# A change to a kernel

A Trainium2 kernel in Tile. Each change is traced through the code before it is run; then its result is given, and at the end why.

## The inputs

From the reference program:

~~~python
D_MODEL = 1024
BATCH = 1
SEQ = 256
DEPTH = 1
D_MIX = D_MODEL
HEAD_DIM = 64
NSA_HEADS = 8
NSA_KV_HEADS = 2
NSA_WIDTH = NSA_HEADS * HEAD_DIM
KV_W = NSA_KV_HEADS * HEAD_DIM
CONV_GROUPS = 8
CONV_WIDTH = D_MIX - NSA_WIDTH
CONV_K = 3
CMP_BLK = 32
CMP_STRIDE = 16
SEL_BLK = 64
SEL_TOPN = 8
WINDOW = 512
Q_BLK = 64
FORCE_SCORE = 1e4
REL_BUCKETS = 32
REL_MAX_DIST = 128
PEER_HEADS = 8
PEER_NKEYS = 128
PEER_EXPERTS = PEER_NKEYS * PEER_NKEYS
PEER_QDIM = 128
PEER_TOPK = 16
PEER_CHUNK = 128
EPS = 1e-6
IN_SIZES = (NSA_WIDTH, KV_W, KV_W, KV_W, KV_W, KV_W, KV_W, NSA_HEADS * 3,
            CONV_WIDTH, CONV_WIDTH, CONV_WIDTH)
IN_COLS = sum(IN_SIZES)
SPLIT_POINTS = tuple(int(v) for v in np.cumsum(IN_SIZES)[:-1])
ATT_HEADS = 8
ATT_HEAD_DIM = 128
ATT_WIDTH = ATT_HEADS * ATT_HEAD_DIM
MOBA_BLOCK = 256
MOBA_TOPK = 3
Q_CHUNK = 128
ROPE_THETA = 500000.0
ROPE_DIM = ATT_HEAD_DIM // 4
GDN_HEADS = 8
GDN_KDIM = 128
GDN_VDIM = 128
GDN_KWIDTH = GDN_HEADS * GDN_KDIM
def setup_inputs(seed=0):
    out = dict(first_inputs(seed))
    for name, value in second_inputs(seed + 1).items():
        if name != "x":
            out[name + "_2"] = value
    return out
def setup_inputs(seed=0):
    import zlib
    import numpy as np
    out = dict(_drawn_inputs(seed))
    spreads = {}
    factors = {'ln_ffn_g': 2.837, 'cmp_pe_k': 8.0, 'norm_attn_g': 3.153, 'norm_conv_g': 3.226}
    for name, (base, spread) in spreads.items():
        noise = np.random.default_rng([zlib.crc32(name.encode()), seed]).standard_normal(out[name].shape)
        drawn = base * np.exp(spread * noise) if base else spread * noise
        out[name] = __import__('jax').numpy.asarray(drawn.astype(out[name].dtype))
    for name, factor in factors.items():
        out[name] = (out[name] * factor).astype(out[name].dtype)
    return out
~~~

## The kernel

This version passes the check below. Parts that the changes do not touch are left out, as marked.

~~~python
import numpy as np
from contextlib import ExitStack
import concourse.bass as bass
import concourse.tile as tile
from concourse import mybir
from concourse._compat import with_exitstack
F32 = mybir.dt.float32
F32R = mybir.dt.float32r
F16 = mybir.dt.float16
I32 = mybir.dt.int32
U32 = mybir.dt.uint32
AF = mybir.ActivationFunctionType
ALU = mybir.AluOpType
AX = mybir.AxisListType
PSUM = bass.MemoryType.PSUM
EPS = 1e-6
NEG = -1e30
class Loads:
    def __init__(self, eng, pool, order, ahead, tag):
        self.eng, self.pool, self.order, self.n, self.tag = eng, pool, order, ahead, tag
        self.loaded = self.used = 0
        self.t = {}
    def fill(self):
        while self.loaded < min(self.used + self.n, len(self.order)):
            t = self.pool.tile([128, 1024], F32, tag=self.tag, name=self.tag)
            self.eng.dma_start(t, self.order[self.loaded])
            self.t[self.loaded] = t
            self.loaded += 1
    def next(self):
        self.fill()
        t = self.t.pop(self.used)
        self.used += 1
        return t
class Splits:
    def __init__(self, nc, loads, pool, ahead):
        self.nc, self.loads, self.pool, self.n = nc, loads, pool, ahead
        self.eng = nc.vector
        self.cut = self.used = 0
        self.hl = {}
        self.part = None
    def upper(self, n=3):
        if self.part is None and self.cut < min(self.used + n, len(self.loads.order)):
            t = self.loads.next()
            h = self.pool.tile([128, 1024], F32R, tag="wh", name="wh")
            self.nc.scalar.copy(h, t)
            self.part = t, h
    def fill(self, n=None):
        n = self.n if n is None else n
        while self.cut < min(self.used + n, len(self.loads.order)):
            self.upper(n)
            t, h = self.part
            l = self.pool.tile([128, 1024], F32R, tag="wl", name="wl")
            self.eng.tensor_tensor(l, t, h.bitcast(F32), op=ALU.subtract)
            self.hl[self.cut] = (h, l)
            self.cut += 1
            self.part = None
            self.loads.fill()
    def take(self, n):
        self.fill(n)
        r = [self.hl.pop(self.used + i) for i in range(n)]
        self.used += n
        return r
    def next(self):
        self.fill(1)
        r = self.hl.pop(self.used)
        self.used += 1
        self.fill()
        return r
class Robin:
    def __init__(self, width):
        self.active, self.queue, self.width = [], [], width
    def add(self, gen):
        self.queue.append(gen)
    def step(self):
        if self.queue and len(self.active) < self.width:
            self.active.append(self.queue.pop(0))
        for g in list(self.active):
            try:
                next(g)
            except StopIteration:
                self.active.remove(g)
        return bool(self.active or self.queue)
    def drain(self):
        while self.step():
            pass
# ... lines 86 to 94 left out
def tile_block(ctx, tc, a, VEC, out):
    nc = tc.nc
    V, S, P, T = nc.vector, nc.scalar, nc.gpsimd, nc.tensor
    ctx.enter_context(tc.manual_schedule())
    const = ctx.enter_context(tc.tile_pool(reuse_waits="tile", name="const", bufs=1))
    raw = ctx.enter_context(tc.tile_pool(reuse_waits="tile", name="raw", bufs=4))
    spl = ctx.enter_context(tc.tile_pool(reuse_waits="tile", name="spl", bufs=3))
    act = ctx.enter_context(tc.tile_pool(reuse_waits="tile", name="act", bufs=1))
    mmp = ctx.enter_context(tc.tile_pool(reuse_waits="tile", name="mmp", bufs=2, space=PSUM))
# ... lines 104 to 106 left out
    def vc(name, i=0, n=None):
        b, o, w = VEC[name]
        return blobs[b][:, o + i:o + i + (w - i if n is None else n)]
    cn = vc
# ... lines 111 to 114 left out
    hH = act.tile([128, 8, 256], F32R, name="hH")
    hL = act.tile([128, 8, 256], F32R, name="hL")
    modT = const.tile([128, 48], F32, name="modT")
    w1 = Loads(nc.sync, raw, [a["w1"][i] for i in range(a["w1"].shape[0])], 4, "raw")
    ws = Splits(nc, w1, spl, 2)
    ph1 = ExitStack()
    nsa = ph1.enter_context(tc.tile_pool(reuse_waits="tile", name="nsa", bufs=1))
    n2 = ph1.enter_context(tc.tile_pool(reuse_waits="tile", name="n2", bufs=2))
    mp = ExitStack()
    modp = mp.enter_context(tc.tile_pool(reuse_waits="tile", name="modp", bufs=1))
    modr = mp.enter_context(tc.tile_pool(reuse_waits="tile", name="modr", bufs=6))
# ... lines 126 to 129 left out
    w1.n = 1
    w1.fill()
    ordr = [u for k in range(8) for u in (8 + k, k)] + list(range(16, 48))
    m1 = Loads(nc.sync, modr, [a["wmod"][i] for i in ordr], 6, "mod")
    m1.fill()
    cb_ = modp.tile([128, 1024], F32, name="cb_")
    for i in range(2):
        ps = mmp.tile([128, 512], F32, tag="mm", name="cps_")
        T.matmul(ps, lhsT=ones[0:1], rhs=crow[:, 512 * i:512 * i + 512], start=True, stop=True)
        S.activation(cb_[:, 512 * i:512 * i + 512], ps, AF.Silu)
    def rstd_bc(parts, n, name, pool=n2):
        ps = mmp.tile([128, 256], F32, tag="mm", name="ss")
# ... lines 142 to 144 left out
        S.activation(r, ps, AF.Sqrt, bias=epst, scale=1.0 / n)
        V.reciprocal(r, r)
        return r
    def mod_col():
        if m1.used == 48:
            return
        u = ordr[m1.used]
        t = m1.next()
        V.tensor_tensor_reduce(t, t, cb_, 1.0, 0.0, ALU.mult, ALU.add, modT[:, u:u + 1])
        m1.fill()
# ... lines 155 to 161 left out
    cw1 = nsa.tile([128, 2, 32, 64], F32, name="cw1")
    bias = nsa.tile([128, 8, 256], F32, name="bias")
    S.activation(sq, xT, AF.Square)
    V.tensor_scalar(b1p, vc("bmod", 8, 8), 1.0, None, op0=ALU.add)
    rs = rstd_bc([sq[:, k] for k in range(8)], 1024, "rs")
    for k in range(8):
        P.tensor_tensor(xr[:, k], xT[:, k], rs, op=ALU.mult)
    ws.eng = P
    for k in range(8):
        mod_col()
        V.tensor_scalar(A1[:, k:k + 1], modT[:, 8 + k:9 + k], b1p[:, k:k + 1], vc("lnmix", k, 1), op0=ALU.add, op1=ALU.mult)
        mod_col()
        V.tensor_tensor(modT[:, k:k + 1], modT[:, k:k + 1], vc("bmod", k, 1), op=ALU.add)
        t = n2.tile([128, 256], F32, tag="aff", name="aff")
# ... lines 176 to 187 stand in the diff
                f()
    def unit_T(parts=None):
        H, L = ws.next()
        ps = mmp.tile([128, 256], F32, tag="mm", name="pj")
        split3(nc, ps, [((H[:, 128 * k:128 * k + 128], L[:, 128 * k:128 * k + 128]), x) for k, x in enumerate(parts or h_parts)], half_way)
        return ps
    def units_T(outs, parts):
        hl = ws.take(len(outs))
        for k, (xh, xl) in enumerate(parts):
            for ps, (H, L) in zip(outs, hl):
                wh, wl = H[:, 128 * k:128 * k + 128], L[:, 128 * k:128 * k + 128]
                T.matmul(ps, lhsT=wh, rhs=xh, start=(k == 0), stop=False)
                T.matmul(ps, lhsT=wh, rhs=xl, start=False, stop=False)
                T.matmul(ps, lhsT=wl, rhs=xh, start=False, stop=(k == 7))
    h_parts = [(hH[:, k], hL[:, k]) for k in range(8)]
    kcT = nsa.tile([128, 2, 256], F32, name="kcT")
    kall = nsa.tile([128, 528], F32, name="kall")
    V.memset(kall, 0.0)
    qT = nsa.tile([128, 4, 256], F32, name="qT")
    vN = nsa.tile([128, 2, 256], F32, name="vN")
    gT = nsa.tile([24, 256], F32, name="gT")
    gN = nsa.tile([128, 2, 24], F32, name="gN")
    zc = nsa.tile([128, 4, 258], F32, name="zc")
    V.memset(zc, 0.0)
    oc = nsa.tile([128, 4, 256], F32, name="oc")
# ... lines 213 to 226 stand in the diff
            for tt in range(2):
                s = slice(128 * tt, 128 * tt + 128)
                for kk in range(4):
                    k = 4 * u + kk
                    cs = slice(256 * kk, 256 * kk + 256)
# ... lines 232 to 249 stand in the diff
            yield
            V.tensor_tensor(zc[:, i, 2:258], unit_T(), ccs, op=ALU.mult)
            yield
            y = n2.tile([128, 256], F32, tag="y", name="y")
            w = lambda j: vc("convw", 3 * i + j, 1)
            V.tensor_scalar(y, zc[:, i, 2:258], w(2), None, op0=ALU.mult)
            V.scalar_tensor_tensor(y, zc[:, i, 1:257], w(1), y, ALU.mult, ALU.add)
            V.scalar_tensor_tensor(y, zc[:, i, 0:256], w(0), y, ALU.mult, ALU.add)
            V.tensor_tensor(oc[:, i], unit_T(), y, op=ALU.mult)
            yield
    kcmp = kall[:, 512:528]
    PcT = nsa.tile([128, 2, 128], F32, name="PcT")
    Vbd = nsa.tile([128, 4, 128], F32, name="Vbd")
    vrep = nsa.tile([16, 128], F32, name="vrep")
    V.memset(vrep, 0.0)
    def compress():
        for i, (w2, pe) in enumerate((("wk2", "pek"), ("wv2", "pev"))):
            blk = n2.tile([128, 32, 15], F32, tag="blk", name="blk")
            src = kcT[:, i]
            win = bass.AP(tensor=src.tensor, offset=src.offset, ap=[src.ap[0], [1, 32], [16, 15]])
            V.tensor_tensor(blk, win, vc(pe).unsqueeze(2).to_broadcast([128, 32, 15]), op=ALU.add)
            yield
            ps = [px.tile([128, 16], F32, tag=t, name="cps") for t in ("t", "o")]
            for l in range(32):
                for g in range(2):
                    T.matmul(ps[g][64 * g:64 * g + 64, 0:15], lhsT=cw1[64 * g:64 * g + 64, i, l], rhs=blk[64 * g:64 * g + 64, l],
# ... lines 276 to 278 left out
            gl = n2.tile([128, 16], F32, tag="gl", name="gl")
# ... lines 280 to 282 left out
            if i == 0:
                p2 = px.tile([128, 16], F32, tag="t", name="cp2")
                T.matmul(p2[:, 0:15], lhsT=vc(w2), rhs=gl[:, 0:15], start=True, stop=True)
                yield
                V.tensor_copy(kcmp[:, 0:15], p2[:, 0:15])
            else:
                p2 = px.tile([16, 128], F32, tag="t", name="cp3")
                T.matmul(p2[0:15], lhsT=gl[:, 0:15], rhs=vc(w2), start=True, stop=True)
                yield
                V.tensor_copy(vrep[0:15], p2[0:15])
                p3 = px.tile([128, 128], F32, tag="t", name="cp4")
                T.matmul(p3, lhsT=cn("rep")[0:16], rhs=vrep, start=True, stop=True)
                yield
                V.tensor_tensor(Vbd, cn("hm").rearrange("p (m c) -> p m c", m=4), p3.unsqueeze(1).to_broadcast([128, 4, 128]), op=ALU.mult)
    def cmp_attn():
        for tt in range(2):
            ps = [px.tile([128, 4, 16], F32, tag="t", name="sc") for _ in range(2)]
            for h in range(8):
                p0 = 64 * (h // 4)
                T.matmul(ps[h // 4][:, h % 4], lhsT=qT[p0:p0 + 64, h % 4, 128 * tt:128 * tt + 128], rhs=kcmp[p0:p0 + 64],
                         start=True, stop=True)
            yield
            e = n2.tile([128, 8, 16], F32, tag="ce", name="ce")
            m = n2.tile([128, 8, 1], F32, tag="cm", name="cm")
            for g in range(2):
                V.tensor_tensor(e[:, 4 * g:4 * g + 4], ps[g], vc("cbias", 128 * tt + 64 * g, 64).rearrange("p (h n) -> p h n", h=4), op=ALU.add)
            V.tensor_reduce(m, e, axis=AX.X, op=ALU.max)
            V.tensor_tensor(e, e, m.to_broadcast([128, 8, 16]), op=ALU.subtract)
            S.activation(e, e, AF.Exp)
            yield
            V.tensor_reduce(m, e, axis=AX.X, op=ALU.add)
            V.reciprocal(m, m)
            V.scalar_tensor_tensor(m, gN[:, tt].rearrange("p (h b) -> p h b", b=3)[:, :, 0:1], cn("rowm")[:, tt:tt + 1], m, ALU.mult, ALU.mult)
            V.tensor_tensor(e, e, m.to_broadcast([128, 8, 16]), op=ALU.mult)
            pt = px.tile([128, 128], F32, tag="t", name="ct")
            T.transpose(pt, e.rearrange("p h n -> p (h n)"), cn("ident"))
            yield
            S.copy(PcT[:, tt], pt)
    ops = {}
    def head(h):
        m, g = h % 4, h // 4
        p0 = 64 * g
        s1 = px.tile([128, 512], F32, tag="s1", name="s1", bufs=1)
        s0 = px.tile([128, 256], F32, tag="s0", name="s0", bufs=1)
        ks = kall[p0:p0 + 64, 0:512]
        T.matmul(s1, lhsT=qT[p0:p0 + 64, m, 128:256], rhs=ks, start=True, stop=True)
        T.matmul(s0, lhsT=qT[p0:p0 + 64, m, 0:128], rhs=ks.rearrange("p (b k) -> p b k", b=2)[:, :, 0:128], start=True, stop=True)
        yield
        e1 = n2.tile([128, 2, 256], F32, tag="e1", name="e1")
        e0 = n2.tile([128, 2, 128], F32, tag="e0", name="e0")
        mx = n2.tile([128, 4], F32, tag="mx", name="mx")
        sm = n2.tile([128, 4], F32, tag="sm", name="sm")
        for b in range(2):
            V.tensor_tensor_reduce(e0[:, b], s0[:, 128 * b:128 * b + 128], bias[:, h, 128:256], 1.0, NEG, ALU.add, ALU.max, mx[:, b:b + 1])
            V.tensor_tensor_reduce(e1[:, b], s1[:, 256 * b:256 * b + 256], bias[:, h], 1.0, NEG, ALU.add, ALU.max, mx[:, 2 + b:3 + b])
        V.tensor_scalar(mx, mx, -1.0, None, op0=ALU.mult)
        yield
        for b in range(2):
            S.activation(e0[:, b], e0[:, b], AF.Exp, bias=mx[:, b:b + 1], accum_out=sm[:, b:b + 1])
            S.activation(e1[:, b], e1[:, b], AF.Exp, bias=mx[:, 2 + b:3 + b], accum_out=sm[:, 2 + b:3 + b])
        yield
        V.reciprocal(sm, sm)
        V.tensor_tensor(sm.rearrange("p (t b) -> p t b", t=2), sm.rearrange("p (t b) -> p t b", t=2), gN[:, :, 3 * h + 1:3 * h + 3], op=ALU.mult)
# ... lines 346 to 349 left out
        t0 = px.tile([128, 2, 256], F32, tag="t", name="t0")
        t1 = px.tile([128, 2, 128], F32, tag="t", name="t1")
        for b in range(2):
            T.transpose(t0[:, b, 0:128], e0[:, b], cn("ident"))
            T.transpose(t0[:, b, 128:256], e1[:, b, 0:128], cn("ident"))
            T.transpose(t1[:, b], e1[:, b, 128:256], cn("ident"))
        yield
        p0t = n2.tile([128, 2, 256], F32, tag="p0", name="p0t")
        p1t = n2.tile([128, 2, 128], F32, tag="p1", name="p1t")
        S.copy(p0t, t0)
        V.tensor_copy(p1t, t1)
        yield
        if g == 0:
            ops[m] = px.tile([128, 256], F32, tag="o", name="ops")
            T.matmul(ops[m], lhsT=Vbd[:, m], rhs=PcT.rearrange("p t k -> p (t k)"), start=True, stop=False, skip_group_check=True)
        o = ops[m]
        for b in range(2):
            vs = lambda kt: vN[:, kt, 128 * b + 64 * g:128 * b + 64 * g + 64]
            last = (b == 1 and g == 1)
            T.matmul(o[p0:p0 + 64], lhsT=vs(0), rhs=p0t[:, b], start=False, stop=False, skip_group_check=True)
            T.matmul(o[p0:p0 + 64, 128:256], lhsT=vs(1), rhs=p1t[:, b], start=False, stop=last, skip_group_check=True)
        yield
        if g == 1:
            S.copy(oa[:, m], ops.pop(m))
    mix = {}
    heads_done = []
# ... lines 376 to 384 stand in the diff
        S.activation(dum, epst, AF.Sqrt)
        sqm = n2.tile([128, 4, 256], F32, tag="sqm", name="sqm", bufs=1)
        S.activation(sqm, oa, AF.Square)
        yield
        ps = px.tile([128, 256], F32, tag="t", name="ss")
        for k in range(4):
            T.matmul(ps, lhsT=ones, rhs=sqm[:, k], start=(k == 0), stop=(k == 3))
        yield
        r = n2.tile([128, 256], F32, tag="rs", name="rs")
        S.activation(r, ps, AF.Sqrt, bias=epst, scale=1.0 / 512)
        yield
        V.reciprocal(r, r)
        ahl = nsa.tile([128, 2, 4, 256], F32R, tag="xr", name="ahl")
        for k in range(4):
            t = n2.tile([128, 256], F32, tag="aff", name="aff")
            V.scalar_tensor_tensor(t, oa[:, k], vc("nmix", k, 1), r, ALU.mult, ALU.mult)
            S.copy(ahl[:, 0, k], t)
            P.tensor_tensor(ahl[:, 1, k], t, ahl[:, 0, k].bitcast(F32), op=ALU.subtract)
            mix[k] = ahl[:, 0, k], ahl[:, 1, k]
# ... lines 404 to 434 stand in the diff
    V.tensor_tensor(modT[:, 16:40], modT[:, 16:40], vc("bmod", 16, 24), op=ALU.add)
    V.scalar_tensor_tensor(A2, modT[:, 32:40], 1.0, vc("lnffn"), ALU.add, ALU.mult)
    ps = px.tile([128, 256], F32, tag="s1", name="ss", bufs=1)
    for i in range(4):
# ... lines 439 to 462 stand in the diff
    T.matmul(ss2, lhsT=ones, rhs=sq2[:, 7], start=False, stop=True)
    rs2 = n2.tile([128, 256], F32, tag="rs", name="rs2")
    S.activation(rs2, ss2, AF.Sqrt, bias=epst, scale=1.0 / 1024)
    V.reciprocal(rs2, rs2)
    prev = None
    for k in range(9):
        if k < 8:
            t = n2.tile([128, 256], F32, tag="aff", name="aff")
            V.scalar_tensor_tensor(t, xT[:, k], A2[:, k:k + 1], rs2, ALU.mult, ALU.mult)
            S.activation(hH[:, k], t, AF.Identity, bias=modT[:, 24 + k:25 + k])
        if prev is not None:
            V.scalar_tensor_tensor(hL[:, k - 1], prev, modT[:, 23 + k:24 + k], hH[:, k - 1].bitcast(F32), ALU.add, ALU.subtract)
        prev = t
    q2 = [mmp.tile([128, 256], F32, tag="mm", name="pj") for _ in range(2)]
    units_T(q2, h_parts)
# ... lines 478 to 489 left out
    actp = pe_.enter_context(tc.tile_pool(reuse_waits="tile", name="actp", bufs=NA + 1))
# ... lines 491 to 493 left out
    gps = pe_.enter_context(tc.tile_pool(reuse_waits="tile", name="gps", bufs=2, space=PSUM))
# ... lines 495 to 498 left out
    V.tensor_copy(iota2, cn("iota").unsqueeze(2).to_broadcast([128, 128, 2]))
# ... lines 500 to 503 left out
    pk = [actp.tile([128, 2, 128], F32, tag="act", name="pk") for _ in range(4)]
    qp = [actp.tile([128, 256], F32, tag="act", name="qp") for _ in range(8)]
    for i in range(4):
        nc.sync.dma_start(pk[i], a["pk"][:, 256 * i:256 * i + 256].rearrange("p (h k) -> p h k", h=2))
    pu = [a["pu"][j] for j in range(NK)]
    pv = [a["pv"][j] for j in range(NK)]
    seq = []
    for half in range(2):
        j0 = half * HALF
        ahead = NA if half else HALF
        seq += [("u", j0 + j) for j in range(ahead)]
        seq.append(("g", half))
        for j in range(HALF):
            seq.append(("v", j0 + j))
            if ahead + j < HALF:
                seq.append(("u", j0 + ahead + j))
    ul = Loads(nc.sync, raw, [pu[j] if k == "u" else pv[j] for k, j in seq if k != "g"], 4, "raw")
# ... lines 521 to 529 stand in the diff
        for p in range(2):
            for hh in range(2):
                ps = rps.tile([128, 4, 128], F32, tag=f"sc{p}{hh}", name="rsc")
                for h4 in range(4):
                    h = 4 * hh + h4
                    T.matmul(ps[:, h4], lhsT=qp[h][64 * p:64 * p + 64, ts_], rhs=pk[h // 2][64 * p:64 * p + 64, h % 2], start=True, stop=True)
                    scs[tt, h, p] = ps[:, h4]
    def top16(chains, n):
        wks = [rp2.tile([128, n], F32, tag="wk", name="wk") for _ in chains]
        for (s, v, x) in chains:
            V.max(v[:, 0:8], s)
        for (s, v, x) in chains:
            V.max_index(x[:, 0:8], v[:, 0:8], s)
# ... lines 543 to 548 left out
    def routing(tt):
# ... lines 550 to 578 left out
        V.tensor_tensor(gt, tv, tv[:, :, 0:1].to_broadcast([128, 8, 16]), op=ALU.subtract)
# ... lines 580 to 582 left out
        for h in range(8):
            eq = rp2.tile([128, 16, NC], F32, tag="eq", name="eq")
            V.tensor_tensor(eq, cn("iota")[:, 0:NC].unsqueeze(1).to_broadcast([128, 16, NC]),
                            txf[:, h].unsqueeze(2).to_broadcast([128, 16, NC]), op=ALU.is_equal)
            P.tensor_tensor(eq, eq, ce[:, h].unsqueeze(1).to_broadcast([128, 16, NC]), op=ALU.mult)
            if h == 0:
                S.activation(gt, gt, AF.Exp)
            eqs.append(eq)
            yield 0.9, 1.85
            if h:
                V.tensor_reduce(ev[:, h - 1], eqs.pop(0), axis=AX.X, op=ALU.add)
                yield 0.9, 0.0
        V.tensor_reduce(sm, gt, axis=AX.X, op=ALU.add)
        V.reciprocal(sm, sm)
        V.tensor_tensor(gt, gt, sm.to_broadcast([128, 8, 16]), op=ALU.mult)
        yield 0.6, 0.0
        V.tensor_reduce(ev[:, 7], eqs.pop(0), axis=AX.X, op=ALU.add)
# ... lines 600 to 602 left out
        pg = gps.tile([128, 128], F32, tag="g", name="pg")
        T.transpose(pe, ev.rearrange("p h k -> p (h k)"), cn("ident"))
        T.transpose(pg, gt.rearrange("p h k -> p (h k)"), cn("ident"))
# ... lines 606 to 613 left out
        V.tensor_scalar(r1, pg, GS, None, op0=ALU.mult)
        V.tensor_copy(gB[:, 0, ts_], r1)
        V.tensor_tensor(gB[:, 1, ts_], r1, gB[:, 0, ts_], op=ALU.subtract)
        yield 1.0, 0.0
    def gates(half, tt):
        built = made = None
        for b in range(18):
            if made is not None:
                S.activation(G[:, :, made[1]:made[1] + 8], made[0].rearrange("p t j -> p j t"), AF.Copy, scale=1.0 / GS)
# ... lines 623 to 643 left out
    def aux0():
        scores(0)
        yield 0.1, 0.0
        for tt in range(2):
            yield from routing(tt)
            yield from gates(0, tt)
    def aux1():
        for tt in range(2):
            yield from gates(1, tt)
# ... lines 653 to 657 left out
    def parts(j):
# ... lines 659 to 661 left out
        S.copy(wh, w)
        V.tensor_tensor(wl, w, wh.bitcast(F32), op=ALU.subtract)
# ... lines 664 to 666 left out
    def run_aux():
        while state["aux"] is not None and clk["dve"] < clk["pe"] + SLACK:
# ... lines 669 to 681 left out
    def pick():
        now = clk["pe"]
        if state["aux"] is not None and max(clk["pool"], now) + 2.35 <= now + AHEAD:
            clk["pool"] = max(clk["pool"], now) + 2.35
            return P
# ... lines 687 to 689 left out
    for kind, j in seq:
        if kind == "u":
            us.eng = pick()
            H, L = us.next()
            ps = mmp.tile([128, 256], F32, tag="mm", name="au")
            split3(nc, ps, [((H[:, 128 * k:128 * k + 128], L[:, 128 * k:128 * k + 128]), x) for k, x in enumerate(h_parts)], mid_aux)
# ... lines 696 to 705 left out
        elif kind == "g":
            for _ in state["aux"] or ():
# ... lines 708 to 714 left out
        else:
            us.eng = V
# ... lines 717 to 728 left out
            H, L = us.next()
            first, last = j == 0, j == NK - 1
            for k in range(8):
                o = po[k // 2][:, k % 2]
                ks = slice(128 * k, 128 * k + 128)
                T.matmul(o, lhsT=H[:, ks], rhs=wh, start=(first and k % 2 == 0), stop=False, skip_group_check=True)
                T.matmul(o, lhsT=H[:, ks], rhs=wl, start=False, stop=False, skip_group_check=True)
                T.matmul(o, lhsT=L[:, ks], rhs=wh, start=False, stop=last, skip_group_check=True)
# ... lines 737 to 750 left out
    ws = Splits(nc, w2l, spl, 2)
    ws.fill()
    wpre = b2.tile([128, 8], F32, name="wpre")
    V.tensor_tensor(wpre, vc("lnfin"), vc("pre2"), op=ALU.mult)
    V.tensor_scalar(vc("convw2"), vc("convw2"), 0.5, None, op0=ALU.mult)
# ... lines 756 to 758 left out
    sA = mmp.tile([128, 256], F32, tag="mm", name="sA")
    sB = mmp.tile([128, 256], F32, tag="mm", name="sB")
    for k in range(8):
# ... lines 762 to 764 left out
        S.activation(q2, xT[:, k], AF.Square, scale=vc("lnfin", k, 1))
        S.activation(q1, xT[:, k], AF.Square)
        T.matmul(sB, lhsT=ones, rhs=q2, start=(k == 0), stop=(k == 7))
        T.matmul(sA, lhsT=ones, rhs=q1, start=(k == 0), stop=(k == 7))
    ou.close()
    qs = ctx.enter_context(tc.tile_pool(reuse_waits="tile", name="qs", bufs=2, space=PSUM))
# ... lines 771 to 773 left out
    V.tensor_tensor(r12, r12, sB, op=ALU.add)
    S.activation(r12, r12, AF.Sqrt, scale=1.0 / 1024)
    S.activation(r1, sA, AF.Sqrt, bias=epst, scale=1.0 / 1024)
    S.activation(dum, epst, AF.Tanh)
    V.reciprocal(r12, r12)
    recip1 = lambda: V.reciprocal(r1, r1)
    for k in range(8):
        t = nmp.tile([128, 256], F32, tag="aff", name="aff")
        V.scalar_tensor_tensor(t, xT[:, k], wpre[:, k:k + 1], r12, ALU.mult, ALU.mult)
        S.copy(hH[:, k], t)
        (P if k % 3 == 2 else V).tensor_tensor(hL[:, k], t, hH[:, k].bitcast(F32), op=ALU.subtract)
# ... lines 785 to 802 left out
    for i, r0 in enumerate((0, 32, 64)):
        P.tensor_copy(sel[:, 8 * i:8 * i + 8], cn("ident")[:, r0:r0 + 8].unsqueeze(2).to_broadcast([128, 8, 128]))
# ... lines 805 to 813 left out
    V.tensor_copy(bT, unit_T()[0:64])
    def decay():
        S.activation(x_, bT[0:8], AF.Identity, bias=vc("adt", 1, 1)[0:8])
        S.activation(u_, x_, AF.Abs)
        S.activation(u_, u_, AF.Exp, scale=-1.0)
        yield
        S.activation(bT[32:64], bT[32:64], AF.Tanh, scale=0.5)
        S.activation(ea, vc("adt", 0, 1)[0:8], AF.Exp)
        yield
        V.tensor_scalar(bT[32:64], bT[32:64], 0.5, 0.5, op0=ALU.mult, op1=ALU.add)
        V.tensor_scalar(z_, u_, 2.0, None, op0=ALU.add)
# ... lines 825 to 827 left out
        V.tensor_tensor(z_, z_, u_, op=ALU.mult)
        V.tensor_tensor(z2, z_, z_, op=ALU.mult)
# ... lines 830 to 836 left out
        V.tensor_scalar(x_, x_, 0.0, None, op0=ALU.max)
# ... lines 838 to 841 left out
        for tt in range(2):
# ... lines 843 to 845 left out
    def conv_unit(ch):
        ps = unit_T()
        w = lambda j: vc("convw2", 4 * ch + j, 1)
        y = w3.tile([128, 256], F32, tag="y", name="y", bufs=3)
        S.activation(y, ps, AF.Copy, scale=w(3))
# ... lines 851 to 853 left out
        ws.upper()
        return y
    late = []
    def silu(dst, y):
        th = w3.tile([128, 256], F32, tag="th", name="th")
        S.activation(th, y, AF.Tanh)
        V.scalar_tensor_tensor(dst, th, 1.0, y, ALU.add, ALU.mult)
    def sum_sq(h, i, z):
        q1 = w3.tile([128, 256], F32, tag="q1", name="q1", bufs=3)
        S.activation(q1, kq[h][:, i], AF.Square)
        late.append(lambda: T.matmul(ssq, lhsT=vc(z, 8 - h, 128), rhs=q1, start=(h == 0 and i == 0), stop=(h == 7 and i == 1)))
    rr_ = sp.tile([128, 256], F32, name="rr_")
    def key_rows():
        S.activation(rr_, ssq, AF.Sqrt, bias=epst)
# ... lines 868 to 871 left out
        S.copy(RH, R)
        V.tensor_tensor(RL, R, RH.bitcast(F32), op=ALU.subtract)
        yield
        yield
        for tt in range(2):
            s = slice(128 * tt, 128 * tt + 128)
            pt = qs.tile([128, 192], F32, tag="c", name="pt2")
            T.transpose(pt[:, 0:128], R[:, s], cn("ident"))
            T.transpose(pt[:, 128:160], bT[32:64, s], cn("ident")[32:64, 32:64])
            V.tensor_copy(RC[:, tt], pt[:, 0:128])
            V.tensor_copy(bC[:, tt], pt[:, 128:160])
        yield
    def gdn_head(h):
        gb = qs.tile([128, 256], F32, tag="a", name="gb")
        rb = qs.tile([128, 2, 256], F32, tag="b", name="rb")
        s1 = qs.tile([128, 2, 128], F32, tag="a", name="gs1")
# ... lines 888 to 891 left out
        T.matmul(s1, lhsT=kq[h][:, 0, 128:256], rhs=kq[h][:, :, 128:256], start=True, stop=True)
        T.matmul(s0, lhsT=kq[h][:, 0, 0:128], rhs=kq[h], start=True, stop=True)
# ... lines 894 to 906 left out
        for c, src, tt in ((0, s0[:, :, 0:128], 0), (1, s1, 1), (2, s0[:, :, 128:256], 0)):
# ... lines 908 to 911 left out
    def v_head(h, vt):
        pt = qs.tile([128, 2, 128], F32, tag="a", name="vt")
        for tt in range(2):
# ... lines 915 to 924 left out
    def invert():
# ... lines 926 to 935 left out
        for _ in range(4):
# ... lines 937 to 950 left out
        for _ in range(4):
            yield
        def blocks(l, q):
            cl = iv["w"].tile([128, 2, 2, 128], F32, tag="cl", name="cl")
            for i in range(2):
                P.tensor_tensor(cl[:, i], MA[:, 2 * q + i, 0, 0:256].rearrange("p (t d) -> p t d", t=2),
                                vc("lv", 128 * l, 128).unsqueeze(1).to_broadcast([128, 2, 128]), op=ALU.mult)
            return cl
        nxt = blocks(0, 0)
        for l in range(3):
            for q in range(4):
# ... lines 962 to 970 left out
                S.copy(xs, px_)
# ... lines 972 to 976 left out
                if l < 2:
# ... lines 978 to 981 left out
                    V.tensor_tensor(Tm[:, hs], Tm[:, hs], pt_, op=ALU.subtract)
                V.tensor_tensor(Um[:, hs], Um[:, hs], pu_, op=ALU.subtract)
                yield
    def gdn_out(h):
        uu = iv["w"].tile([128, 2, 128], F32, tag="uu", name="uu", bufs=3)
        p1 = qs.tile([128, 128], F32, tag="a", name="p1")
        T.matmul(p1, lhsT=Um[:, h, 0], rhs=bv[:, h, 0], start=True, stop=True)
        yield
        S.copy(uu[:, 0], p1)
        yield
        p2 = qs.tile([128, 128], F32, tag="b", name="p2")
        T.matmul(p2, lhsT=MA[:, h, 0, 256:384], rhs=uu[:, 0], start=True, stop=True)
        yield
        V.tensor_tensor(bv[:, h, 1], bv[:, h, 1], p2, op=ALU.subtract)
        yield
        p3 = qs.tile([128, 128], F32, tag="a", name="p3")
        T.matmul(p3, lhsT=Um[:, h, 1], rhs=bv[:, h, 1], start=True, stop=True)
        yield
        S.copy(uu[:, 1], p3)
# ... lines 1001 to 1006 left out
        S.copy(bv[:, h], po_)
        for tt in range(2):
# ... lines 1009 to 1011 left out
    def norm_b(h):
        if h == 0:
            S.activation(gss, gss, AF.Sqrt, bias=epst, scale=1.0 / 128)
            S.activation(dum, epst, AF.Tanh)
            V.reciprocal(gss, gss)
        for tt in range(2):
            V.tensor_scalar(bv[:, h, tt], bv[:, h, tt], gss[:, 2 * h + tt:2 * h + tt + 1], None, op0=ALU.mult)
        yield
        pt = qs.tile([128, 256], F32, tag="c", name="gt2")
        for tt in range(2):
            T.transpose(pt[:, 128 * tt:128 * tt + 128], bv[:, h, tt], cn("ident"))
        yield
        V.scalar_tensor_tensor(zb[:, h], pt, vc("gnw"), zb[:, h], ALU.mult, ALU.mult)
        yield
        yield from two_part((hH, hL), zb, [h])
    def rope():
        prev = None
        for g in range(4):
            for x in (qa, ka):
# ... lines 1031 to 1033 left out
                for t, o in ((xs_, 0), (sw, 256)):
                    P.tensor_tensor(t, t, vc("rope", o, 256)[0:32].unsqueeze(1).to_broadcast([32, 2, 256]), op=ALU.mult)
                if prev is not None:
                    V.tensor_tensor(prev[0], prev[0], prev[1], op=ALU.add)
                    if x is qa:
                        roped.append(g - 1)
                prev = (xs_, sw)
                yield
        V.tensor_tensor(prev[0], prev[0], prev[1], op=ALU.add)
        roped.append(3)
# ... lines 1044 to 1046 left out
    def att_head(h):
        while len(roped) <= h // 2:
# ... lines 1049 to 1055 left out
        V.tensor_tensor_reduce(e[:, 0:128], s[:, 0:128], cn("mq"), 1.0, NEG, ALU.add, ALU.max, mx[:, 0:1])
        V.tensor_tensor(e[:, 256:384], s[:, 256:384], cn("mq"), op=ALU.add)
        V.tensor_copy(e[:, 128:256], s[:, 128:256])
        V.tensor_reduce(mx[:, 1:2], e[:, 128:384], axis=AX.X, op=ALU.max)
        V.tensor_scalar(mx[:, 0:2], mx[:, 0:2], -sc2, None, op0=ALU.mult)
        yield
        S.activation(e[:, 0:128], e[:, 0:128], AF.Exp, bias=mx[:, 0:1], scale=sc2, accum_out=mx[:, 2:3])
        S.activation(e[:, 128:384], e[:, 128:384], AF.Exp, bias=mx[:, 1:2], scale=sc2, accum_out=mx[:, 3:4])
# ... lines 1064 to 1068 left out
        pt = qs.tile([128, 384], F32, tag="c", name="ap")
        for i in range(3):
            T.transpose(pt[:, 128 * i:128 * i + 128], e[:, 128 * i:128 * i + 128], cn("ident"))
        yield
        pT = iv["a"].tile([128, 384], F32, tag="apT", name="apT")
        S.copy(pT, pt)
        yield
        while len(gated_) <= h:
            yield
        o = qs.tile([128, 256], F32, tag="c", name="ao")
        T.matmul(o, lhsT=va[:, 0, 128 * h:128 * h + 128], rhs=pT[:, 0:256], start=True, stop=False)
# ... lines 1080 to 1082 left out
    def two_part(dst, src, hs):
        for h in hs:
            S.activation(dst[0][:, h], src[:, h], AF.Copy, scale=0.5)
            V.scalar_tensor_tensor(dst[1][:, h], src[:, h], 0.5, dst[0][:, h].bitcast(F32), ALU.mult, ALU.subtract)
            yield
    def silu_gate(z):
        ps = unit_T()
        t = w3.tile([128, 256], F32, tag="th", name="th")
        S.activation(t, ps, AF.Tanh, scale=0.5)
        V.scalar_tensor_tensor(z, t, 1.0, ps, ALU.add, ALU.mult)
        ws.upper()
    gd, at, misc = Robin(1), Robin(1), Robin(1)
    pace = [(0, 0, 0), (1, 1, 1)]
    def slot(i=1):
        for r, n in zip((gd, at, misc), pace[i]):
            for _ in range(n):
                r.step()
    hooks.append(lambda: slot(0))
    marks.clear()
    marks.add(4)
# ... lines 1103 to 1105 left out
    for n in range(18):
        if n < 16:
            h, i = n // 2, n % 2
            ws.eng = V if n % 3 == 2 or n < 4 else P
            y = conv_unit(8 * (1 - i) + h)
        else:
            S.copy(qa[:, n - 16], unit_T())
# ... lines 1113 to 1123 left out
    misc.drain()
    P.memset(TU, 0.0)
    for h in range(2, 8):
        S.copy(qa[:, h], unit_T())
        ws.upper()
# ... lines 1129 to 1137 left out
    for h in range(8):
        S.copy(ka[:, h], unit_T())
        ws.upper()
        slot()
    gd.drain()
# ... lines 1143 to 1146 left out
    ws.eng = V
    for n in range(2):
        ps = [mmp.tile([128, 512], F32, tag="mm", name="pva") for _ in range(2)]
        for u in range(4):
            H, L = ws.next()
            for tt in range(2):
                s = slice(128 * tt, 128 * tt + 128)
                for kk in range(2):
                    k = 2 * u + kk
                    cs = slice(512 * kk, 512 * kk + 512)
                    T.matmul(ps[tt], lhsT=hH[:, k, s], rhs=H[:, cs], start=(k == 0), stop=False)
                    T.matmul(ps[tt], lhsT=hH[:, k, s], rhs=L[:, cs], start=False, stop=False)
                    T.matmul(ps[tt], lhsT=hL[:, k, s], rhs=H[:, cs], start=False, stop=(k == 7))
                if tt == 0:
                    half_way(4)
            ws.upper()
            slot()
        for tt in range(2):
            S.copy(va[:, tt, 512 * n:512 * n + 512], ps[tt])
    at.width = 3
# ... lines 1167 to 1185 left out
    for h in range(8):
        silu_gate(za[:, h])
        gated_.append(h)
# ... lines 1189 to 1192 left out
    at.drain()
    gd.drain()
# ... lines 1195 to 1198 left out
    at.width = 1
    at.add(two_part((aH, aL), za, range(8)))
    gd.width = 3
    for h in range(8):
        gd.add(gdn_out(h))
    def first_out():
        for k in range(8):
            V.scalar_tensor_tensor(xT[:, k], xT[:, k], vc("lnfin", k, 1), r1, ALU.mult, ALU.mult)
# ... lines 1207 to 1209 left out
    for g in (ga_, gb_):
        for h in range(8):
            S.activation(g[:, h], unit_T(), AF.Tanh, scale=0.5)
            ws.upper()
            slot()
    at.drain()
    gd.drain()
    def branch(xh, xl):
        H, L = ws.next()
        ps = mmp.tile([128, 256], F32, tag="mm", name="br")
        split3(nc, ps, [((H[:, 128 * k:128 * k + 128], L[:, 128 * k:128 * k + 128]), (xh[:, k], xl[:, k])) for k in range(8)], half_way)
        return ps
    gd.width = 2
# ... lines 1223 to 1225 left out
    for k in range(8):
        V.scalar_tensor_tensor(ga_[:, k], ga_[:, k], 1.0, branch(aH, aL), ALU.add, ALU.mult)
        ws.upper()
        slot()
    gd.drain()
# ... lines 1231 to 1233 left out
    def transposed():
        for k in range(8):
            pt = qs.tile([128, 2, 128], F32, tag="c", name="xt")
            for tt in range(2):
                T.transpose(pt[:, tt], xT[:, k, 128 * tt:128 * tt + 128], cn("ident"))
            yield
            S.copy(x3n[:, :, 128 * k:128 * k + 128], pt)
# ... lines 1241 to 1247 left out
    for k in range(8):
        t = w3.tile([128, 256], F32, tag="y", name="ob", bufs=3)
        V.scalar_tensor_tensor(t, gb_[:, k], 1.0, branch(hH, hL), ALU.add, ALU.mult)
        V.tensor_tensor(t, t, ga_[:, k], op=ALU.add)
        ws.upper()
        S.activation(mH[:, k], t, AF.Copy, scale=0.5)
        V.scalar_tensor_tensor(mL[:, k], t, 0.5, mH[:, k].bitcast(F32), ALU.mult, ALU.subtract)
        slot()
    at.drain()
# ... lines 1257 to 1260 left out
    for n in range(2):
        pf = [qs.tile([128, 512], F32, tag="ab"[n], name="pf") for _ in range(2)]
        ns = slice(512 * n, 512 * n + 512)
        for u in range(4):
            H, L = ws.next()
# ... lines 1266 to 1273 left out
        for tt in range(2):
# ... lines 1275 to 1278 left out
    for tt in range(2):
        r = rf[:, tt:tt + 1]
        V.tensor_tensor(r, st[:, tt, 0:1], st[:, tt, 1:2], op=ALU.add)
        S.activation(r, r, AF.Sqrt, bias=epst, scale=1.0 / 1024)
# ... lines 1283 to 1287 left out
def _t_unit(w, cols):
    k = w.shape[0] // 128
    n = len(cols)
    u = w[:, cols].reshape(k, 128, n).transpose(1, 0, 2)
    if n < 128:
        u = np.concatenate([u, np.zeros((128, k, 128 - n), w.dtype)], axis=2)
    return u.reshape(128, k * 128)
def _n_units(w, c0, n):
    k = w.shape[0] // 128
    per = 1024 // n
    u = w[:, c0:c0 + n].reshape(k // per, per, 128, n).transpose(0, 2, 1, 3)
    return [u[i].reshape(128, 1024) for i in range(k // per)]
# ... lines 1300 to 1307 left out
def _vec(blob, parts):
    off = 0
    for name, a in parts:
        VEC[name] = (blob, off, a.shape[1])
        off += a.shape[1]
    return np.concatenate([a.astype(np.float32, copy=False) for _, a in parts], axis=1)
def layout(inp):
    g = {k: np.asarray(v) for k, v in inp.items()}
    f32 = np.float32
    L = {}
    x = g["x"][0]
    L["xT"] = x.T.reshape(8, 128, 256).transpose(1, 0, 2).reshape(128, 2048)
    L["c"] = g["c"]
    L["wmod"] = g["w_mod"][0].T.reshape(48, 128, 1024)
# ... lines 1322 to 1333 stand in the diff
    wo = g["w_out"][0]
    perm = np.concatenate([np.concatenate([r(64 * m, 64 * m + 64), r(64 * (m + 4), 64 * (m + 4) + 64)]) for m in range(4)]
                          + [r(512, 1024)])
    wo = wo[perm]
    units += [_t_unit(wo, r(128 * i, 128 * i + 128)) for i in range(8)]
    wq = g["peer_wq"][0]
    units += [_t_unit(wq, r(128 * i, 128 * i + 128)) for i in range(8)]
    L["w1"] = np.stack(units)
    u = g["peer_u"][0].reshape(128, 128, 8, 128)
    L["pu"] = u.transpose(1, 3, 2, 0).reshape(128, 128, 1024)
    L["pv"] = g["peer_v"][0].reshape(128, 128, 1024).transpose(1, 0, 2)
    w2 = g["w_in_2"][0]
    bd2 = np.zeros((1024, 128), f32)
    bd2[:, 0:8] = w2[:, 8200:8208]
    bd2[:, 32:40] = w2[:, 8192:8200]
    units = [_t_unit(bd2, r(128))]
    def tu(base, i):
        return _t_unit(w2, r(base + 128 * i, base + 128 * i + 128))
    for i in range(8):
        units += [tu(5120, i), tu(4096, i)]
    for base in (0, 1024):
        units += [tu(base, i) for i in range(8)]
    units += _n_units(w2, 2048, 512) + _n_units(w2, 2560, 512)
    for base in (6144, 3072, 7168, 8208, 9232):
        units += [tu(base, i) for i in range(8)]
    for n in ("w_branch_a_2", "w_branch_b_2"):
        units += [_t_unit(g[n][0], r(128 * i, 128 * i + 128)) for i in range(8)]
    units += _n_units(g["w_out_2"][0], 0, 512) + _n_units(g["w_out_2"][0], 512, 512)
    L["w2"] = np.stack(units)
# ... lines 1363 to 1365 left out
    def cw1(a):
        t = a.reshape(32, 64, 64).transpose(1, 0, 2).reshape(64, 2048)
        return np.concatenate([t, t], axis=0)
    L["cw1"] = np.stack([cw1(g["cmp_wk1"][0]), cw1(g["cmp_wv1"][0])])
# ... lines 1370 to 1372 left out
    def pe(a):
        return np.concatenate([a.T, a.T], axis=0)
# ... lines 1375 to 1379 left out
    L["rbias"] = rb.reshape(128, 2048)
# ... lines 1381 to 1386 left out
    pg = np.concatenate([g["norm_attn_g"][0][perm[:512]], g["norm_conv_g"][0]])
    parts = [
        ("bmod", _col(g["b_mod"][0])), ("lnmix", _col(g["ln_mix_g"][0])), ("lnffn", _col(g["ln_ffn_g"][0])),
        ("nmix", _col(pg)), ("convw", g["conv_w"][0][:, 0].reshape(3, 4, 128).transpose(2, 1, 0).reshape(128, 12)),
# ... lines 1391 to 1402 left out
    parts.append(("adt", al))
    con = [("ident", np.eye(128, dtype=f32)), ("iota", np.broadcast_to(np.arange(128, dtype=f32), (128, 128)))]
# ... lines 1405 to 1408 left out
    for mm in range(4):
        for gg in range(2):
            hm[:, mm, gg] = (hn // 16 == mm + 4 * gg)[:, None]
# ... lines 1412 to 1429 left out
    rope[0:32, 0:256] = np.concatenate([cos, cos])
    rope[0:32, 256:512] = np.concatenate([-sin, sin])
    L["blk2"] = _vec("blk2", [("mk", mk), ("mq", mq), ("zk", zk), ("zq", zq), ("lv", np.concatenate(lv, axis=1)), ("rope", rope)])
    return {k: np.ascontiguousarray(v) for k, v in L.items()}
def kernel(**inputs):
    import concourse.bacc as _bacc
    from concourse.bass_utils import run_bass_kernel_spmd as _run
# ... lines 1437 to 1444 left out
~~~

## The check

Each version is built for the chip and then run in the instruction-level simulator with its race detector on. The run must end, and the outputs must be finite and agree with the reference within bounds. A version can fail by a data race, a semaphore race, a deadlock, NaN or inf, wrong values, a read of memory that it has not written, or a refusal by the build. The simulator fills memory that was never written with NaN and refuses most reads of bytes that still belong to an earlier tile. Tile gives a tile its slot at its first write; tiles of one tag take their slots in the order in which the code first writes them, while other ready work may be reordered; a deadlock over slots is found when the kernel is built. The race detector takes semaphore waits and drains, with what follows from them, as order. Queue order serves between TensorE's matmuls and transposes, except in the row-tile case below; on another engine it does not order a compute instruction's write after an earlier compute instruction's read, whatever the distance. It also counts as data races, when nothing orders them, two engines on one PSUM bank and 32-partition quadrant, reads included; two matmuls from different row tiles of one tiling mode into one bank and quadrant; and two Pool instructions in which different Q7 cores both read or both write the same 16 partitions, the cores being counted from each operand's start partition. A wait on an engine's compute instruction covers its earlier compute instructions. Most reads of SBUF or PSUM bytes last written under another tensor's name are refused, padding included.

## Change 1, to the kernel above

~~~diff
--- before.py
+++ after.py
@@ -176,12 +176,12 @@
         V.tensor_scalar(t, xr[:, k], A1[:, k:k + 1], modT[:, k:k + 1], op0=ALU.mult, op1=ALU.add)
         S.copy(hH[:, k], t)
         (V if k == 7 else P).tensor_tensor(hL[:, k], t, hH[:, k].bitcast(F32), op=ALU.subtract)
-        if k in (1, 3):
-            w1.n += 1
-            ws.fill(w1.n)
+        if k == 3:
+            w1.n = 2
+            ws.fill(2)
     w1.n = 4
     ws.eng = P
-    hooks, marks = [], {2, 4, 6}
+    hooks, marks = [], {3, 7}
     def half_way(i):
         if i in marks:
             for f in hooks:
@@ -213,14 +213,24 @@
     oa = nsa.tile([128, 4, 256], F32, name="oa")
     px = ph1.enter_context(tc.tile_pool(reuse_waits="tile", name="px", bufs=2, space=PSUM))
     def proj():
-        o3 = [mmp.tile([128, 256], F32, tag="mm", name="pj") for _ in range(2)] + [px.tile([128, 256], F32, tag="o", name="pj")]
-        units_T(o3, h_parts)
+        o2 = [mmp.tile([128, 256], F32, tag="mm", name="pj") for _ in range(2)]
+        units_T(o2, h_parts)
         for i in range(2):
-            S.copy(kcT[:, i], o3[i])
-        S.copy(kall[:, 0:256], o3[2])
-        yield "kc"
-        S.copy(kall[:, 256:512], unit_T())
-        yield
+            S.copy(kcT[:, i], o2[i])
+        yield
+        S.activation(gT, unit_T()[0:24], AF.Tanh, scale=0.5)
+        yield
+        for m in range(4):
+            S.activation(qT[:, m], unit_T(), AF.Copy, scale=0.125)
+            if m == 0:
+                for tt in range(2):
+                    pt = px.tile([128, 24], F32, tag="s1", name="pg", bufs=1)
+                    T.transpose(pt, gT[:, 128 * tt:128 * tt + 128], cn("ident")[0:24, 0:24])
+                    V.tensor_scalar(gN[:, tt], pt, 0.5, 0.5, op0=ALU.mult, op1=ALU.add)
+            yield
+        for i in range(2):
+            S.copy(kall[:, 256 * i:256 * i + 256], unit_T())
+            yield
         ps = [px.tile([128, 256], F32, tag=t, name="pv", bufs=1) for t in ("s1", "s0")]
         for u in range(2):
             H, L = ws.next()
@@ -232,18 +242,11 @@
                     T.matmul(ps[tt], lhsT=hH[:, k, s], rhs=H[:, cs], start=(k == 0), stop=False)
                     T.matmul(ps[tt], lhsT=hH[:, k, s], rhs=L[:, cs], start=False, stop=False)
                     T.matmul(ps[tt], lhsT=hL[:, k, s], rhs=H[:, cs], start=False, stop=(k == 7))
-            yield
-        for tt in range(2):
-            S.copy(vN[:, tt], ps[tt])
-        S.activation(gT, unit_T()[0:24], AF.Tanh, scale=0.5)
-        yield
-        for tt in range(2):
-            pt = px.tile([128, 24], F32, tag="t", name="pg")
-            T.transpose(pt, gT[:, 128 * tt:128 * tt + 128], cn("ident")[0:24, 0:24])
-            V.tensor_scalar(gN[:, tt], pt, 0.5, 0.5, op0=ALU.mult, op1=ALU.add)
-        for m in range(4):
-            S.activation(qT[:, m], unit_T(), AF.Copy, scale=0.125)
-            yield "q" if m == 3 else None
+                half_way(3 + 4 * tt)
+            if u == 1:
+                for tt in range(2):
+                    S.copy(vN[:, tt], ps[tt])
+            yield
         for i in range(4):
             ccs = n2.tile([128, 256], F32, tag="cc", name="cc")
             S.copy(ccs, unit_T())
@@ -376,9 +379,6 @@
     def counted(g):
         yield from g
         heads_done.append(1)
-    def then_wide(g):
-        yield from g
-        rr.width = 3
     def norm_attn():
         while len(heads_done) < 8:
             yield
@@ -404,31 +404,32 @@
             yield
     dum = const.tile([128, 1], F32, name="dum")
     rr = Robin(1)
-    hooks.append(rr.step)
-    n = 0
-    for tag in proj():
-        n += 1
+    def beside():
+        rr.step()
+        if units[0] > 1 and m1.used < min(40, 16 + 2 * units[0]):
+            mod_col()
+    units = [0]
+    hooks.append(beside)
+    for _ in proj():
+        units[0] += 1
+        n = units[0]
         if n == 1:
             nc.sync.dma_start(nsav, a["nsav"])
-        if n in (2, 4):
-            nc.sync.dma_start(cw1[:, n // 2 - 1], a["cw1"][n // 2 - 1])
-        if n == 3:
+            for i in range(2):
+                nc.sync.dma_start(cw1[:, i], a["cw1"][i])
+            nc.sync.dma_start(bias, a["rbias"])
             rr.add(compress())
-        if n == 6:
-            nc.sync.dma_start(bias, a["rbias"])
-        if tag == "q":
-            rr.add(then_wide(cmp_attn()))
+            rr.add(cmp_attn())
+        if n == 10:
+            rr.drain()
+            rr.width = 3
             for m in range(4):
                 rr.add(counted(head(m)))
                 rr.add(counted(head(m + 4)))
             rr.add(norm_attn())
-        if n > 7:
-            mod_col()
-            mod_col()
-    rr.drain()
+    while len(heads_done) < 8:
+        rr.step()
     hooks.clear()
-    while m1.used < 40:
-        mod_col()
     sqc = n2.tile([128, 4, 256], F32, tag="sqm", name="sqc", bufs=1)
     for i in range(4):
         S.activation(sqc[:, i], oc[:, i], AF.Square)
@@ -439,24 +440,25 @@
         T.matmul(ps, lhsT=ones, rhs=sqc[:, i], start=(i == 0), stop=(i == 3))
     r = n2.tile([128, 256], F32, tag="rs", name="rs")
     S.activation(r, ps, AF.Sqrt, bias=epst, scale=1.0 / 512)
+    rr.drain()
     V.reciprocal(r, r)
     for k in range(4, 8):
         t = n2.tile([128, 256], F32, tag="aff", name="aff")
         V.scalar_tensor_tensor(t, oc[:, k - 4], vc("nmix", k, 1), r, ALU.mult, ALU.mult)
         S.copy(hH[:, k], t)
-        P.tensor_tensor(hL[:, k], t, hH[:, k].bitcast(F32), op=ALU.subtract)
+        V.tensor_tensor(hL[:, k], t, hH[:, k].bitcast(F32), op=ALU.subtract)
         mix[k] = hH[:, k], hL[:, k]
     sq2 = nsa.tile([128, 8, 256], F32, tag="sq", name="sq2")
     ss2 = px.tile([128, 256], F32, tag="s0", name="ss2", bufs=1)
     mixed = [mix[k] for k in range(8)]
-    o3 = [mmp.tile([128, 256], F32, tag="mm", name="pj") for _ in range(2)] + [px.tile([128, 256], F32, tag="o", name="pj")]
-    units_T(o3, mixed)
+    o2 = [mmp.tile([128, 256], F32, tag="mm", name="pj") for _ in range(2)]
+    units_T(o2, mixed)
     for k in range(8):
-        ps = o3[k] if k < 3 else unit_T(mixed)
+        ps = o2[k] if k < 2 else unit_T(mixed)
         V.scalar_tensor_tensor(xT[:, k], ps, modT[:, 16 + k:17 + k], xT[:, k], ALU.mult, ALU.add)
         S.activation(sq2[:, k], xT[:, k], AF.Square)
-        if k > 2:
-            for i in {3: range(3)}.get(k, [k - 1]):
+        if k > 1:
+            for i in {2: range(2)}.get(k, [k - 1]):
                 T.matmul(ss2, lhsT=ones, rhs=sq2[:, i], start=(i == 0), stop=False)
         mod_col()
     V.tensor_tensor(modT[:, 40:48], modT[:, 40:48], vc("bmod", 40, 8), op=ALU.add)
@@ -521,9 +523,14 @@
     us = Splits(nc, ul, spl, 2)
     for h in range(2):
         S.copy(qp[h], q2[h])
+    us.eng = V
     for h in range(2, 8):
-        S.copy(qp[h], unit_T())
-    ul.fill()
+        if h == 7:
+            us.fill(1)
+        ps = unit_T()
+        if h == 7:
+            us.fill(2)
+        S.copy(qp[h], ps)
     scs = {}
     def scores(tt):
         ts_ = slice(128 * tt, 128 * tt + 128)
@@ -1322,12 +1329,13 @@
     w = g["w_in"][0]
     r = np.arange
     o = dict(q=0, kc=512, vc=640, ks=768, vs=896, kw=1024, vw=1152, gt=1280, cb=1304, cc=1816, ch=2328)
-    units = [_t_unit(w, r(o[n], o[n] + 128)) for n in ("kc", "vc", "ks", "kw")]
-    vsvw = np.concatenate([w[:, o["vs"]:o["vs"] + 128], w[:, o["vw"]:o["vw"] + 128]], axis=1)
-    units += _n_units(vsvw, 0, 256)
+    units = [_t_unit(w, r(o[n], o[n] + 128)) for n in ("kc", "vc")]
     units.append(_t_unit(w, r(o["gt"], o["gt"] + 24)))
     for m in range(4):
         units.append(_t_unit(w, np.concatenate([r(64 * m, 64 * m + 64), r(64 * (m + 4), 64 * (m + 4) + 64)])))
+    units += [_t_unit(w, r(o[n], o[n] + 128)) for n in ("ks", "kw")]
+    vsvw = np.concatenate([w[:, o["vs"]:o["vs"] + 128], w[:, o["vw"]:o["vw"] + 128]], axis=1)
+    units += _n_units(vsvw, 0, 256)
     for i in range(4):
         for n in ("cc", "ch", "cb"):
             units.append(_t_unit(w, r(o[n] + 128 * i, o[n] + 128 * i + 128)))
~~~

### Trace

1. The hunks in order.
 - Affine loop: one `ws.fill(2)` at k=3, and marks {3,7} (tags raw, wh, wl).
 - `proj`: two-way `units_T`, then gT, q, ks/kw, v. Tag "s1" now holds `pg`, and `half_way` is called inside the v loop.
 - `then_wide` is removed.
 - Driver: hook `beside`, `rr.drain()` at n=10, then `while len(heads_done) < 8`. The early full drain and the `mod_col` top-up go.
 - Tail: `rr.drain()` moves below the `sqc` norm, hL moves to V, and the w_out block goes two-way.
 - PEER queries: `us.fill(1)` and `us.fill(2)` around h=7.
 - Layout: the order of the w1 units.

2. Does the split prefetch hold? At k=3, `w1.n = 2` and `ws.fill(2)` cuts two pairs in spl (3 slots). `take(2)` uses exactly those two. The third wh and wl come after the matmuls that read the first pair are emitted. This closes.

3. Does the layout match the reads? Layout order: kc, vc, gt, q0..q3, ks, kw, v (2 units), then cc/ch/cb. `proj` takes 2, then gT, four q, two kall, two `ws.next()` and twelve conv units. They agree. The yields are 1, 2, 3-6, 7-8, 9-10, then 11-22.

4. PSUM banks: mm 2, t 2, o 2, s1 1, s0 1, which is 8. `pg` takes s1 twice, each read by V before the next transpose. `pv` follows in s1 and s0, and is copied to vN before n=10, when heads may start. This closes.

5. Can `cmp_attn` start before qT[:, 3] is written? `compress` is added at n=1. The gT unit gives steps 1-2 and the q units give 3-10, so qT[:, 3] is written after step 10. `compress` shows two yields at i=0 (`blk`, `p2`) and three at i=1. Lines 276-278 and 280-282 are left out. A yield after the matmuls and one after gl would give 9 in all, the stop on step 10 and `cmp_attn` at step 11. A periodic yield in the l loop would make it later still. Nothing printed shows an early start, but the margin rests on unseen lines. gN is written after q0.

6. Is modT complete? 16 columns exist after the affine loop. The cap is 16+2·units and each unit from units[0]=2 calls the hook twice. After the unit run at units[0]=m, `used` is 16+2(m-1), so 40 is reached at m=13, before the last unit at 21. This needs `split3`, whose body is left out, to call the hook at index 7. The last eight columns come in the w_out loop: 48. On that reading it closes.

7. Where does `norm_attn` stand when the while loop ends? `head` has printed yields after the score matmuls, the negation of mx, the exps, the transposes, the p0t/p1t copies and the o matmuls: six. Lines 346-349 stand between the gN multiply and the transposes. They must scale e0 and e1, and every other handover between engines here is marked by a yield, so seven yields and eight `next` calls is the likely reading.

8. Run `Robin` with width 3, one add per step.
 - head 1: steps 1-8; head 2: 2-9; head 3: 3-10.
 - head 4: 9-16; head 5: 10-17; head 6: 11-18.
 - head 7: 17-24; head 8: 18-25; `norm_attn` is active from step 19.
 Units 11 to 22 offer 12·2 = 24 steps. So at the end of `proj` seven heads are done, and the while loop makes step 25. In it head 8 ends first and appends. `norm_attn`, later in the same list, leaves its loop, writes `sqm` and stops at its first yield. Its `T.matmul(ps, lhsT=ones, rhs=sqm[:, k]...)` is not emitted yet. If the hook missed index 7, fewer steps would be offered and the while loop would stop at the same point.

9. What follows in program order? `sqc = n2.tile(..., tag="sqm", name="sqc", bufs=1)` shares the only slot with `sqm`. `S.activation(sqc[:, i], oc[:, i], AF.Square)` is its first write and needs `sqm` released. The release needs the four TensorE matmuls that read `sqm`. Those are emitted only by the moved `rr.drain()`, after `T.matmul(ps, lhsT=ones, rhs=sqc[:, i]...)`. The kernel uses `manual_schedule()`, taken here to keep each engine's program order. Then PE waits at the sqc matmul for ACT, and ACT waits at the sqc write for the sqm matmul behind it on PE. That is a cycle. The Trainium skill's PSUM page says that MATMULs start and complete in program order, so the chip does not lift the later one forward.

10. Could this be avoided? With only six yields per head the last head ends at step 22. Step 23 would emit the sqm matmuls before `sqc`, and no cycle would remain. The old code drained `rr` before `sqc`, which emitted every reader of `sqm` first.

11. Remaining places. For hL on V, the V subtract waits for the S copy of hH. In the w_out block, `o2` uses both mm slots. k=0 and k=1 are read in order before `unit_T` takes a slot for k=2, and the `sq2` matmuls cover 0,1 at k=2, then k-1, then 7 at the end. `us.fill(1)` holds unit 7 plus one pair, and `us.fill(2)` comes after unit 7's matmuls: three wh slots at most. All close.

12. The slot cycle between `sqm` and `sqc` is met when the kernel is built, before any value is compared. It rests on one yield in lines 346-349 and on program order per engine. The early-start question in step 5 is weaker. The forecast is a deadlock.

Verdict before the run: it deadlocks (chance of passing: 27 in 100).

### Result

The version deadlocked.

~~~text
DeadlockException: Deadlock detected!
Tile mod_1756 (needed by I-1757, InstDMACopy from kernel.py::26) is waiting for a slot of tag 'mod' (without tag= or offset=, a tile's tag is its name) of pool 'modr' (bufs=6); all of that tag's slots are held by mod_1014, mod_1059, mod_1092, mod_1134, mod_1157, mod_980.
Tile sqc_1645 (needed by I-1646, InstActivation from kernel.py::435) is waiting for a slot of tag 'sqm' of pool 'n2' (bufs=1); all of that tag's slots are held by sqm_1643.
If the tiles on a line above must be live at the same time, raise bufs= for their tag or give some of them another tag.
  line 1449, in kernel: with tile.TileContext(nc) as tc:
~~~

## Trying a fix

Step 9 found it: `sqc_1645`, first written by I-1646 at line 435, wants tag `sqm`'s one slot, held by `sqm_1643`, whose matmuls follow in the moved drain. `mod_1756` is a consequence: its slot's release lies behind on V. A repair can emit those matmuls first.

~~~diff
--- before.py
+++ after.py
@@ -430,4 +430,5 @@
     while len(heads_done) < 8:
         rr.step()
+    rr.step()
     hooks.clear()
     sqc = n2.tile([128, 4, 256], F32, tag="sqm", name="sqc", bufs=1)
~~~

One further step takes `norm_attn` from its `sqm` yield past the four matmuls, so every reader of `sqm` precedes `sqc`; the rest stays in the late drain. Until then its `ps` holds one of two `t` slots that nothing else wants, and the two `r` tiles fit `rs`. No space is added. The risk is a fault hidden by the deadlock, chiefly a `cmp_attn` that reads `qT` too early, step 5's open point. Chance of passing: 77 in 100.

The patched version passed the check.

The pass confirms that the slot cycle is gone and that the check finds no second fault behind it; the patched version was not run on a chip. The patch cures the fault for the check. One `rr.step()` emits the `sqm` matmuls ahead of `sqc`, the order the shared slot requires, and the later `rr.drain()` still carries the rest of `norm_attn`. Nothing else of the change is given up, though no hunk was tested alone.

## Why change 1 failed

The deciding rule is the check's slot rule, seen at work in the message: a tile's first write waits until its slot is released, which needs every reader of the earlier tile. Under `manual_schedule()` a reader emitted, on its own engine, behind work that waits on that write can never run.

On a chip. The build stops while the instructions are being ordered, so no program exists and nothing reaches a chip.

The trace in hindsight. The forecast was right, and by the real cause. Steps 8 and 9 decided it: step 9 holds, and so does the point at which step 8 leaves `norm_attn`.

Step 7 guessed a seventh yield in left-out lines 346-349, and step 10 rightly noted that six would avoid the cycle. The message settles where `norm_attn` stood, though not the number of yields: the numbers of the two tiles leave room for only the `sqm` activation between them, so no `sqm` matmul had been emitted. The deadlock also bears out the program order per engine that step 9 assumed.

The start of `cmp_attn` in step 5 and the index 7 hook in step 6 rest on left-out lines. The patched version keeps both, and passed.

To carry over. When a change moves a generator's drain past a tile that shares a tag with one of the generator's tiles and needs its slot, find the yield where the generator is suspended at that point. Then check that no reader of its tile is emitted, on that reader's engine, behind the new tile's first write or behind anything that waits on that write.
